# A change to a kernel

A Trainium2 kernel in raw Bass. Each change is traced through the code before it is run; then its result is given, and at the end why.

## The inputs

From the reference program:

~~~python
D_MODEL = 2048
BATCH = 1
SEQ = 256
DEPTH = 1
EPS = 1e-6
D_MIX = D_MODEL
D_CONV = D_MIX // 4
CONV_WIDTH = 31
D_GLA = D_MIX // 2
GLA_HEADS = 4
GLA_DK = D_GLA // 2 // GLA_HEADS
GLA_DV = D_GLA // GLA_HEADS
GLA_KEY = GLA_HEADS * GLA_DK
GLA_RANK = 16
GLA_GATE_NORMALIZER = 16.0
GLA_CHUNK = 64
D_FOX = D_MIX - D_CONV - D_GLA
FOX_HEADS = 4
FOX_DH = D_FOX // FOX_HEADS
FOX_BLOCK = 128
IN_SPLITS = (D_CONV, D_CONV, GLA_KEY, GLA_KEY, D_GLA, D_GLA, GLA_RANK, D_FOX, D_FOX, D_FOX, FOX_HEADS)
D_IN = 2 * D_CONV + 2 * GLA_KEY + 2 * D_GLA + GLA_RANK + 3 * D_FOX + FOX_HEADS
N_GROUPS = 4
EXPERTS_PER_GROUP = 8
D_EXPERT = D_MODEL // 4
TOP_K_INNER = 2
kernel_name = 'hymba_style_conv_gla_fox_hmoe'
_drawn_inputs = setup_inputs
def setup_inputs(seed: int = 0) -> dict:
    key = jax.random.key(seed)
    ks = jax.random.split(key, 24)
    f32 = jnp.float32
    nrm = lambda k, shape, s: jax.random.normal(k, shape, f32) * s
    L = DEPTH
    return {
        'x': nrm(ks[0], (BATCH, SEQ, D_MODEL), 1.0),
        'norm1_g': 1.0 + nrm(ks[1], (L, D_MODEL), 0.02),
        'w_in': nrm(ks[2], (L, D_MODEL, D_IN), D_MODEL ** -0.5),
        'conv_w': nrm(ks[3], (L, CONV_WIDTH, D_CONV), CONV_WIDTH ** -0.5),
        'conv_b': nrm(ks[4], (L, D_CONV), 0.01),
        'conv_ln_g': 1.0 + nrm(ks[5], (L, D_CONV), 0.02),
        'conv_ln_b': nrm(ks[6], (L, D_CONV), 0.01),
        'gla_w2': nrm(ks[7], (L, GLA_RANK, GLA_KEY), GLA_RANK ** -0.5),
        'gla_b2': nrm(ks[8], (L, GLA_KEY), 0.01),
        'gla_norm_g': 1.0 + nrm(ks[9], (L, GLA_DV), 0.02),
        'fox_f_b': 2.0 + nrm(ks[10], (L, FOX_HEADS), 0.5),
        'w_out': nrm(ks[11], (L, D_MIX, D_MODEL), D_MIX ** -0.5),
        'norm2_g': 1.0 + nrm(ks[12], (L, D_MODEL), 0.02),
        'router_group_w': nrm(ks[13], (L, D_MODEL, N_GROUPS), D_MODEL ** -0.5),
        'router_group_b': nrm(ks[14], (L, N_GROUPS), 0.01),
        'router_expert_w': nrm(ks[15], (L, N_GROUPS, D_MODEL, EXPERTS_PER_GROUP), D_MODEL ** -0.5),
        'router_expert_b': nrm(ks[16], (L, N_GROUPS, EXPERTS_PER_GROUP), 0.01),
        'ffn_w_gate': nrm(ks[17], (L, N_GROUPS, EXPERTS_PER_GROUP, D_MODEL, D_EXPERT), D_MODEL ** -0.5),
        'ffn_w_up': nrm(ks[18], (L, N_GROUPS, EXPERTS_PER_GROUP, D_MODEL, D_EXPERT), D_MODEL ** -0.5),
        'ffn_w_down': nrm(ks[19], (L, N_GROUPS, EXPERTS_PER_GROUP, D_EXPERT, D_MODEL), D_EXPERT ** -0.5),
        'final_norm_g': 1.0 + nrm(ks[20], (D_MODEL,), 0.02),
    }
def setup_inputs(seed=0):
    import zlib
    import numpy as np
    out = dict(_drawn_inputs(seed))
    spreads = {}
    factors = {'conv_b': 5.547,
     'conv_ln_g': 17.144,
     'conv_ln_b': 34.989,
     'gla_b2': 24.744,
     'gla_norm_g': 13.041,
     'router_group_b': 14.442,
     'router_expert_b': 14.041,
     'final_norm_g': 8.21,
     'fox_f_b': 3.196,
     'norm2_g': 4.461}
    for name, (base, spread) in spreads.items():
        noise = np.random.default_rng([zlib.crc32(name.encode()), seed]).standard_normal(out[name].shape)
        drawn = base * np.exp(spread * noise) if base else spread * noise
        out[name] = __import__('jax').numpy.asarray(drawn.astype(out[name].dtype))
    for name, factor in factors.items():
        out[name] = (out[name] * factor).astype(out[name].dtype)
    return out
~~~

## The kernel

This version passes the check below. Parts that the changes do not touch are left out, as marked.

~~~python
from contextlib import ExitStack
import concourse.bass as bass
from concourse import mybir
F32 = mybir.dt.float32
I32 = mybir.dt.int32
U32 = mybir.dt.uint32
ALU = mybir.AluOpType
ACT = mybir.ActivationFunctionType
AX_X = mybir.AxisListType.X
P = 128
EPS = 1e-6
NEG = -1e30
def hybrid_layer(nc, x, norm1_g, w_in, conv_w, conv_b, conv_ln_g, conv_ln_b, gla_w2, gla_b2, gla_norm_g,
                 fox_f_b, w_out, norm2_g, router_group_w, router_group_b, router_expert_w, router_expert_b,
                 ffn_w_gate, ffn_w_up, ffn_w_down, final_norm_g, out):
    _, T, D = x.shape
    TT = T // P
    KD = D // P
    _, TAPS, D_CONV = conv_w.shape
    CC = D_CONV // P
    _, RANK, GLA_KEY = gla_w2.shape
    DV = gla_norm_g.shape[1]
    H = GLA_KEY // P
    D_GLA = H * DV
    FH = fox_f_b.shape[1]
    D_FOX = D - D_CONV - D_GLA
    DH = D_FOX // FH
    CHUNK = 64
    NCH = T // CHUNK
    GATE_NORM = 16.0
    _, NG, EPG, _, F = ffn_w_gate.shape
    NE = NG * EPG
    QF = F // P
    COLS = 512
    HALF = KD // 2 * COLS
    NARROW, WIDE = 32, 64
    PER_EXPERT = T // WIDE
    MAX_BLOCKS = NE + 2 * T // WIDE
    assert (TT, KD, CC, H, FH, DH, DV, NE, QF) == (2, 16, 4, 4, 4, P, 2 * P, 32, 4)
    O_CA, O_CG = 0, D_CONV
    O_Q = 2 * D_CONV
    O_K = O_Q + GLA_KEY
    O_V = O_K + GLA_KEY
    O_G = O_V + D_GLA
    O_LOW = O_G + D_GLA
    O_FQ = O_LOW + RANK
    O_FV = O_FQ + 2 * D_FOX
    O_FF = O_FV + D_FOX
# ... lines 49 to 53 left out
    x_v = x[0].rearrange("(tt p) d -> p tt d", p=P)
    out_v = out[0].rearrange("(tt p) d -> p tt d", p=P)
    with ExitStack() as ctx:
        def sb(name, shape, dt=F32):
            return ctx.enter_context(nc.sbuf_tensor(name, shape, dt))
        def sem(name):
            return ctx.enter_context(nc.semaphore(name))
        wbuf = sb("wbuf", [P, 3, 2, HALF])
        y = sb("y", [P, TT, D])
        hT = sb("hT", [P, KD, T])
        mixT = sb("mixT", [P, KD, T])
        ident = sb("ident", [P, P])
        before = sb("before", [P, P])
# ... lines 67 to 74 left out
        NVEC = 4 * CC + DV // P + KD
# ... lines 76 to 84 left out
        arena = sb("arena", [P, 13312])
        at = [0]
        def carve(n):
            at[0] += n
            assert at[0] <= 13312
            return arena[:, at[0] - n:at[0]]
        projT = carve(6 * CC * T)
# ... lines 92 to 102 left out
        w2 = gla_v_flat[:, 768:768 + GLA_KEY]
        lowT = gla_v_flat[:, 1280:1280 + T]
        ftmp = gla_v_flat[:, 1536:2048]
        zneg = k_inv
        zln = gk
        probs = mixT[:, CC:CC + 6, :].rearrange("p a b -> p (a b)").rearrange("p (h c) -> p h c", h=FH)
        probsT = projT[:, 16 * T:22 * T].rearrange("p (h c) -> p h c", h=FH)
        att = projT[:, 16 * T:20 * T].rearrange("p (h c) -> p h c", h=H)
        def state(h, n):
            i = h * (NCH - 1) + n
            return mixT[:, CC + i, :] if i < 8 else projT[:, (12 + i) * T:(13 + i) * T]
# ... lines 114 to 130 left out
        bank = [ctx.enter_context(nc.psum_tensor(f"bank{n}", [P, 512], F32)) for n in range(8)]
        x_in = [sem(f"x_in{t}") for t in range(TT)]
# ... lines 133 to 136 left out
        w_full = [[sem(f"w_full{b}{h}") for h in range(2)] for b in range(3)]
        w_free = [sem(f"w_free{b}") for b in range(3)]
# ... lines 139 to 141 left out
        act_link = sem("act_link")
        sumsq1 = sem("sumsq1")
        mean1 = sem("mean1")
        root1 = sem("root1")
        xs_made = sem("xs_made")
        xs_turned = sem("xs_turned")
        hT_made = sem("hT_made")
        rows_turned = sem("rows_turned")
        vecs_made = sem("vecs_made")
        small_done = sem("small_done")
# ... lines 152 to 160 left out
        used = sem("used")
        proj_done = sem("proj_done")
        proj_read = sem("proj_read")
        gla_ready = sem("gla_ready")
        fq_scaled = sem("fq_scaled")
        sig_made = sem("sig_made")
        scores_done = sem("scores_done")
# ... lines 168 to 237 left out
        root3 = sem("root3")
        out_made = sem("out_made")
        out_stored = sem("out_stored")
        FRONT_ROUNDS = 5
        ss1, ms1, rt1, r1 = (stat[:, 2 * n:2 * n + 2] for n in range(4))
        ss2 = stat[:, 8:16].rearrange("p (t c) -> p t c", t=TT)
        st2, ms2, rt2, r2 = (stat[:, 16 + 2 * n:18 + 2 * n] for n in range(4))
# ... lines 245 to 248 left out
        def rcarve(n):
            ra[0] += n
            return rt[:, ra[0] - n:ra[0]]
# ... lines 252 to 283 left out
        MB = MAX_BLOCKS + 1
        NT = MB + NE
        SIZE = 3 * NT + 3 * MB + 2
        tables_f = rcarve(SIZE)[0:1]
        tables = rcarve(SIZE)[0:1].bitcast(I32)
        B_EXPERT, L_EXPERT = 0, MB
        B_START, L_BLOCKS = NT, NT + MB
        B_LOAD = 2 * NT
        B_OFF = 3 * NT
        B_TOKENS = B_OFF + MB
        B_WIDE = B_TOKENS + MB
        N_BLOCKS, N_LOADS = B_WIDE + MB, B_WIDE + MB + 1
        assert ra[0] <= 1600
        def heads3(ap, inner):
            return ap.rearrange("p (h c) -> p h c", c=inner)
        block = ctx.enter_context(nc.Block())
        @block.sync
        def _(sp):
            for t in range(TT):
                sp.dma_start(y[:, t, :], x_v[:, t, :]).then_inc(x_in[t], 16)
            def load(b, half, src):
                dst = wbuf[:, b, half, :].rearrange("p (k c) -> p k c", k=src.shape[1])
                sp.dma_start(dst, src).then_inc(w_full[b][half], 16)
            chunks = [(w_in_v, off + i * COLS) for i in range(2) for off in (O_CA, O_Q, O_FQ)]
            chunks += [(w_in_v, O_FV), (w_in_v, O_V), (w_in_v, O_V + COLS), (w_in_v, O_G), (w_in_v, O_G + COLS)]
            chunks += [(w_out_v, c * COLS) for c in range(D // COLS)]
            for n, (src, off) in enumerate(chunks):
                if n >= 3:
                    sp.wait_ge(w_free[n % 3], n // 3)
                for half in range(2):
                    load(n % 3, half, src[:, 8 * half:8 * half + 8, off:off + COLS])
            def load_gate_up(e, half):
                ks = slice(8 * half, 8 * half + 8)
                load(half, 0, gate_v[e][:, ks, :])
                load(half, 1, up_v[e][:, ks, :])
            def load_down(e):
                load(2, 0, down_v[e][:, 0:2, :])
                load(2, 1, down_v[e][:, 2:4, :])
            for half in range(2):
                sp.wait_ge(w_free[half], FRONT_ROUNDS)
                load_gate_up(0, half)
            sp.wait_ge(w_free[2], FRONT_ROUNDS)
            load_down(0)
            sp.wait_ge(tables_made, 1)
            loads = sp.value_load(tables[0:1, N_LOADS:N_LOADS + 1], min_val=2, max_val=NE)
            with sp.Fori(1, loads) as j:
                e = sp.value_load(tables[0:1, bass.ds(j + L_EXPERT, 1)], min_val=1, max_val=NE - 1)
                blocks = sp.value_load(tables[0:1, bass.ds(j + L_BLOCKS, 1)], min_val=1, max_val=MAX_BLOCKS)
                sp.wait_ge(gu_half, blocks)
                load_gate_up(e, 0)
                sp.wait_ge(gu_done, blocks)
                load_gate_up(e, 1)
                sp.wait_ge(down_done, blocks)
                load_down(e)
            for t in range(TT):
                sp.wait_ge(out_made, t + 1)
                sp.dma_start(out_v[:, t, :], y[:, t, :]).then_inc(out_stored, 16)
            sp.wait_ge(out_stored, 16 * TT)
        @block.gpsimd
        def _(pool):
            steps = [0]
            def step(ins):
                steps[0] += 1
                ins.then_inc(pool_step, 1)
                pool.wait_ge(pool_step, steps[0])
# ... lines 349 to 373 left out
        def _(act):
            def row(ap):
                return ap.rearrange("a (r p) -> (a r) p", p=P)
            act.dma_start(g1T[:, :], norm1_g[0].rearrange("(p k) -> p k", k=KD)).then_inc(g1_in, 16)
            small = w_in[0].rearrange("(p k) c -> p k c", k=KD)
            act.dma_start(w_small[:, :, 0:FH], small[:, :, O_FF:O_FF + FH]).then_inc(params_in, 16)
            act.dma_start(w_small[:, :, 32:32 + RANK], small[:, :, O_LOW:O_LOW + RANK]).then_inc(params_in, 16)
            act.dma_start(w2[32:32 + RANK, :], gla_w2[0]).then_inc(params_in, 16)
# ... lines 382 to 386 left out
                r0 += n
            act.dma_start(tap_rows, conv_w[0].rearrange("k (r p) -> (k r) p", p=P)).then_inc(params_in, 16)
            act.dma_start(g2T[:, :], norm2_g[0].rearrange("(p k) -> p k", k=KD)).then_inc(params_in, 16)
            links = [0]
            def link(ins):
                links[0] += 1
                ins.then_inc(act_link, 1)
                act.wait_ge(act_link, links[0])
            for t in range(TT):
                act.wait_ge(x_in[t], 16)
                nc.scalar.activation(mixT[:, 8 * t:8 * t + 8, :].rearrange("p a b -> p (a b)"), y[:, t, :],
                                     ACT.Square, accum_out=ss1[:, t:t + 1]).then_inc(sumsq1, 1)
            for t in range(TT):
                act.wait_ge(mean1, t + 1)
                nc.scalar.activation(rt1[:, t:t + 1], ms1[:, t:t + 1], ACT.Sqrt).then_inc(root1, 1)
            act.dma_start(wr[:, :, 0:NG], router_group_w[0].rearrange("(k p) g -> p k g", p=P)).then_inc(router_in, 16)
            for g in range(NG):
                act.dma_start(wr[:, :, NG + EPG * g:NG + EPG * (g + 1)],
                              router_expert_w[0, g].rearrange("(k p) e -> p k e", p=P)).then_inc(router_in, 16)
            act.dma_start(br[:, 0:NG], router_group_b.partition_broadcast(P).rearrange("p a g -> p (a g)")).then_inc(router_in, 16)
            act.dma_start(br[:, NG:NG + NE], router_expert_b.rearrange("a g e -> a (g e)").partition_broadcast(P)
                          .rearrange("p a g -> p (a g)")).then_inc(router_in, 16)
            with act.Fori(0, 2) as i:
                for n in range(3 * CC):
                    if n % CC < CC - 1:
                        act.wait_ge(proj_done, i * (3 * (CC - 1)) + (n // CC * (CC - 1) + n % CC + 1))
                    else:
                        act.wait_ge(w_free[n // CC], i + 1)
                    dst = projT[:, bass.ds(i * (CC * T) + (n // CC * 2 * CC + n % CC) * T, T)]
                    nc.scalar.activation(dst, bank[n % 3][:, 0:T], ACT.Copy).then_inc(proj_read, 1)
            uses = [0]
            def read_proj(dst, func=ACT.Copy):
                n = uses[0]
                chunk = n // TT
                uses[0] += 1
                if n % TT == 0:
                    act.wait_ge(proj_done, 6 * (CC - 1) + chunk + 1)
                else:
                    act.wait_ge(w_free[chunk % 3], 2 + chunk // 3 + 1)
                nc.scalar.activation(dst, bank[n % 3][:, :], func).then_inc(proj_read, 1)
            act.wait_ge(f_abs, 1)
            link(nc.scalar.activation(ftmp[0:FH, 0:T], ftmp[0:FH, 0:T], ACT.Exp))
# ... lines 429 to 441 left out
            for h in range(FH):
                act.wait_ge(max_made, TT * (h + 1))
                for t in range(TT):
                    lo, n = (0, P) if t == 0 else (P, 2 * P)
                    nc.scalar.activation(probs[:, h, lo:lo + n], bank[4 + h][:, lo:lo + n], ACT.Exp,
                                         bias=nmax[:, TT * h + t:TT * h + t + 1],
                                         accum_out=psum_row[:, TT * h + t:TT * h + t + 1]).then_inc(exp_made, 1)
            read_proj(gla_v[:, 0, 0:COLS])
            read_proj(gla_v[:, 1, 0:COLS])
            nc.scalar.activation(conv_y, conv_y, ACT.Sigmoid).then_inc(sig_made, 1)
            for h in range(FH):
                act.wait_ge(pv_done, h + 1)
                nc.scalar.activation(mixT[:, 12 + h, :], bank[4 + h][:, 0:T], ACT.Copy).then_inc(pv_read, 1)
            read_proj(gla_v[:, 0, COLS:2 * COLS])
            read_proj(gla_v[:, 1, COLS:2 * COLS])
# ... lines 457 to 460 left out
            for h in range(H):
                act.wait_ge(gla_o_done, TT * (h + 1))
                for t in range(TT):
# ... lines 464 to 466 left out
                    nc.scalar.activation(k_inv[:, n % 4 * DV:(n % 4 + 1) * DV], bank[4 + h][:, t * DV:(t + 1) * DV], ACT.Square,
                                         accum_out=gss[:, n:n + 1]).then_inc(gla_sq, 1)
            read_proj(gla_g[:, 1, COLS:2 * COLS], ACT.Silu)
            act.wait_ge(conv_centred, 1)
            nc.scalar.activation(conv_u, conv_y, ACT.Square).then_inc(conv_sq, 1)
            act.wait_ge(gla_ms, 1)
            nc.scalar.activation(grt, gms, ACT.Sqrt).then_inc(gla_root, 1)
            act.wait_ge(conv_ve, 1)
            nc.scalar.activation(conv_u[:, 0:T], conv_u[:, 0:T], ACT.Sqrt).then_inc(conv_root, 1)
            act.wait_ge(conv_norm, 1)
            for c in range(CC):
                nc.scalar.activation(mixT[:, c, :], conv_y[:, c * T:(c + 1) * T], ACT.Silu,
                                     scale=lngT[:, c:c + 1], bias=lnbT[:, c:c + 1]).then_inc(conv_out, 1)
            for n in range(H * TT):
                act.wait_ge(og_turned, n + 1)
                for half in range(2):
                    h, t = n // TT, n % TT
                    nc.scalar.activation(mixT[:, CC + 2 * h + half, t * P:(t + 1) * P],
                                         bank[4 + n % 4][:, half * P:(half + 1) * P], ACT.Copy,
                                         scale=gnT[:, half:half + 1]).then_inc(og_made, 1)
            for c in range(D // COLS):
                for t in range(TT):
                    act.wait_ge(y_added, TT * c + t + 1)
                    link(nc.scalar.activation(junk, y[:, t, c * COLS:(c + 1) * COLS], ACT.Square,
                                              accum_out=ss2[:, t, c:c + 1]))
            nc.scalar.activation(junk[:, 0:1], ss2[:, 0, 0:1], ACT.Copy).then_inc(sumsq2, 1)
            act.dma_start(final_g, final_norm_g.rearrange("(a d) -> a d", a=1).partition_broadcast(P)
                          .rearrange("p a d -> p (a d)")).then_inc(final_g_in, 16)
            act.wait_ge(mean2, 1)
            nc.scalar.activation(rt2, ms2, ACT.Sqrt).then_inc(root2, 1)
            act.wait_ge(logitsT_done, 1)
            nc.scalar.activation(logitsT[0:NG + NE, :], bank[3][0:NG + NE, 0:T], ACT.Copy).then_inc(logitsT_made, 1)
            act.wait_ge(h2_made, 1)
            nc.scalar.activation(mixT[:, 0:8, :].rearrange("p a b -> p (a b)"), y[:, 0, :], ACT.Copy,
                                 scale=r2[:, 0:1]).then_inc(h2_made, 1)
            act.wait_ge(r_in, 1)
            for t in range(TT):
                nc.scalar.activation(gexp[:, t, :], glog[:, t, 0:NG], ACT.Exp, bias=gneg[:, t:t + 1],
                                     accum_out=gsum[:, t:t + 1]).then_inc(r_exp, 1)
            act.wait_ge(r_in, 2)
            nc.scalar.activation(eexp, ediff, ACT.Exp).then_inc(r_exp, 1)
            def expert(n, S):
# ... lines 509 to 514 left out
                act.wait_ge(gu_done, n + 1)
                nc.scalar.activation(gu_sb[:, 0:width], bank[4][:, 0:width], ACT.Copy).then_inc(gu_read, 1)
                act.wait_ge(gu_turned, n + 1)
                J = P // S
# ... lines 519 to 535 left out
            for t in range(TT):
                act.wait_ge(y_added, 8 * blocks + 4 * (t + 1))
                nc.scalar.activation(mixT[:, 8 * t:8 * t + 8, :].rearrange("p a b -> p (a b)"), y[:, t, :],
                                     ACT.Square, accum_out=ss3[:, t:t + 1]).then_inc(mean3, 1)
            for t in range(TT):
                act.wait_ge(root3, 2 * t + 1)
                nc.scalar.activation(rt3[:, t:t + 1], ms3[:, t:t + 1], ACT.Sqrt).then_inc(root3, 1)
        @block.vector
        def _(dve):
            links = [0]
            def link(ins):
                links[0] += 1
                ins.then_inc(dve_link, 1)
                dve.wait_ge(dve_link, links[0])
            V = nc.vector
            for t in range(TT):
                dve.wait_ge(sumsq1, t + 1)
                V.tensor_scalar(ms1[:, t:t + 1], ss1[:, t:t + 1], 1.0 / D, EPS, ALU.mult, ALU.add).then_inc(mean1, 1)
            for t in range(TT):
                dve.wait_ge(root1, t + 1)
                link(V.reciprocal(r1[:, t:t + 1], rt1[:, t:t + 1]))
                V.tensor_scalar(mixT[:, 8 * t:8 * t + 8, :].rearrange("p a b -> p (a b)"), y[:, t, :],
                                r1[:, t:t + 1], None, ALU.mult).then_inc(xs_made, 1)
            dve.wait_ge(g1_in, 16)
            for n in range(2 * KD // 4):
                dve.wait_ge(xs_turned, n + 1)
                t, k = n // 4, n % 4 * 4
                ins = V.tensor_tensor(hT[:, k:k + 4, t * P:(t + 1) * P],
                                      bank[n][:, :].rearrange("p (k c) -> p k c", k=4),
                                      g1T[:, k:k + 4].unsqueeze(2).to_broadcast([P, 4, P]), ALU.mult)
                ins.then_inc(proj_read if n < 3 else hT_made, 1)
            dve.wait_ge(rows_turned, 1)
            V.tensor_copy(vecT[:, :], bank[3][:, 0:NVEC])
            V.tensor_copy(tapT[:, :], bank[3][:, P:P + TAPS * CC]).then_inc(vecs_made, 1)
# ... lines 570 to 591 left out
                                           0.0, ALU.mult, ALU.add)
            link(ins)
            V.tensor_copy(last[:, :], cum.rearrange("p (n c) -> p n c", c=CHUNK)[:, :, CHUNK - 1]).then_inc(cum_made, 1)
            dve.wait_ge(proj_read, 3 + 6 * CC)
            V.tensor_scalar(fq, fq, float(DH) ** -0.5, None, ALU.mult).then_inc(fq_scaled, 1)
            dve.wait_ge(grown, 1)
            V.scalar_tensor_tensor(gq, gq, float(P) ** -0.5, k_inv, ALU.mult, ALU.mult).then_inc(used, 1)
# ... lines 599 to 601 left out
            V.tensor_tensor(cum.rearrange("p (n c) -> p n c", c=CHUNK),
                            last[:, :].unsqueeze(2).to_broadcast([P, H * NCH, CHUNK]),
                            cum.rearrange("p (n c) -> p n c", c=CHUNK), ALU.subtract).then_inc(used, 1)
            dve.wait_ge(gla_ready, 1)
            dve.wait_ge(grown, 3)
# ... lines 607 to 670 left out
            V.tensor_tensor(y3, y3, bank[3][:, 0:T].unsqueeze(1).to_broadcast([P, CC, T]),
                            ALU.subtract).then_inc(conv_centred, 1)
            dve.wait_ge(gla_sq, H * TT)
            V.tensor_scalar(gms, gss, 1.0 / DV, EPS, ALU.mult, ALU.add).then_inc(gla_ms, 1)
            dve.wait_ge(conv_var, 1)
            V.tensor_scalar(conv_u[:, 0:T], bank[3][:, 0:T], EPS, None, ALU.add).then_inc(conv_ve, 1)
            dve.wait_ge(gla_root, 1)
            link(V.reciprocal(gr, grt))
            dve.wait_ge(proj_read, 3 + 6 * CC + 10)
            for h in range(H):
                for t in range(TT):
                    n = TT * h + t
# ... lines 683 to 690 left out
            def turned(c):
                for t in range(TT):
                    n = TT * c + t
                    dve.wait_ge(x1_turned, n + 1)
                    V.tensor_tensor(hT[:, 4 * c:4 * c + 4, t * P:(t + 1) * P],
                                    bank[4 + n % 4][:, :].rearrange("p (k c) -> p k c", k=4),
                                    g2nT[:, 4 * c:4 * c + 4].unsqueeze(2).to_broadcast([P, 4, P]),
                                    ALU.mult).then_inc(x1T_made, 1)
            for c in range(D // COLS):
                for t in range(TT):
                    n = TT * c + t
                    if t == 0:
                        dve.wait_ge(wo_done, c + 1)
                    else:
                        dve.wait_ge(w_free[(5 + c) % 3], 2 + (5 + c) // 3 + 1)
                    cols = y[:, t, c * COLS:(c + 1) * COLS]
                    V.tensor_tensor(cols, bank[(34 + n) % 3][:, :], cols, ALU.add).then_inc(y_added, 1)
                if c >= 1:
# ... lines 709 to 739 left out
            for t in range(TT):
                link(V.max(etop[:, t, :], esel[:, t, :]))
                link(V.max_index(eidx[:, t, :], etop[:, t, :], esel[:, t, :]))
            V.tensor_tensor(ediff, etop[:, :, 1], etop[:, :, 0], ALU.subtract).then_inc(r_in, 1)
            link(V.tensor_copy(eidxf, eidx[:, :, 0:2]))
            for t in range(TT):
# ... lines 746 to 769 left out
            link(V.tensor_scalar(current, count[0:NE, 0:MB], bank[1][0:NE, 2 * NE + 2:2 * NE + 3], None,
                                 ALU.is_ge))
            V.tensor_tensor(current, current, passed[:, 0:MB], ALU.subtract).then_inc(passed_made, 1)
            dve.wait_ge(tables_summed, 1)
            V.tensor_copy(tables_f[:, N_BLOCKS:N_LOADS + 1], bank[1][0:1, P + 3 * NT:P + 3 * NT + 2])
# ... lines 775 to 786 left out
            link(V.tensor_scalar(wide_f, wide_f, float(NARROW), None, ALU.is_gt))
            V.tensor_copy(tables, tables_f).then_inc(tables_made, 1)
            link(V.scalar_tensor_tensor(rank, bank[1][:, 0:TT * NE], 1.0, mask, ALU.add, ALU.mult))
            link(V.tensor_scalar(rank, rank, 1.0, None, ALU.subtract))
# ... lines 791 to 806 left out
            def column(base, e, t):
                return base[:, bass.ds(e + t * NE, 1)]
            def select(e, off):
                slots = count[:, bass.ds(off, WIDE)]
                for t in range(TT):
                    ins = V.tensor_scalar(sel[:, t, :], slots, column(rank, e, t), None, ALU.is_equal)
                ins.then_inc(sel_made, 1)
                for t in range(TT):
                    ins = V.tensor_scalar(selw[:, t, :], slots, column(rank, e, t), column(comb, e, t), ALU.is_equal,
                                          ALU.mult)
                ins.then_inc(selw_made, 1)
            def expert(n, S):
                J = P // S
# ... lines 820 to 866 left out
        def _(pe):
# ... lines 868 to 870 left out
            for n in range(2 * KD // 4):
# ... lines 872 to 874 left out
                for i in range(4):
                    ins = nc.tensor.transpose(bank[n][:, i * P:(i + 1) * P], xs[:, t, :, n % 4 * 4 + i], ident[:, :])
                ins.then_inc(xs_turned, 1)
            pe.wait_ge(hT_made, 5)
            with pe.Fori(0, 2) as i:
                for b in range(3):
                    for half in range(2):
                        pe.wait_ge(w_full[b][half], i * 16 + 16)
                    for c in range(CC):
                        n = b * CC + c
                        pe.wait_ge(proj_read, i * (3 * CC) + (n + 1))
                        for k in range(KD):
                            at_k = k % 8 * COLS + c * P
                            ins = mm(bank[n % 3][:, 0:T], wbuf[:, b, k // 8, at_k:at_k + P], hT[:, k, :],
                                     start=(k == 0), stop=(k == KD - 1))
                        ins.then_inc(proj_done if c < CC - 1 else w_free[b], 1)
            uses = [6 * CC]
            loads = [0]
            def tokens(t):
                n = uses[0]
                uses[0] += 1
                b, r = loads[0] % 3, 2 + loads[0] // 3
                if t == 0:
                    for half in range(2):
                        pe.wait_ge(w_full[b][half], 16 * (r + 1))
                pe.wait_ge(proj_read, n + 1)
                for k in range(KD):
                    ins = mm(bank[n % 3][:, :], hT[:, k, t * P:(t + 1) * P],
                             wbuf[:, b, k // 8, k % 8 * COLS:(k % 8 + 1) * COLS], start=(k == 0), stop=(k == KD - 1))
                ins.then_inc(w_free[b] if t else proj_done, 1)
                loads[0] += t
            pe.wait_ge(params_in, 16 * 12)
# ... lines 907 to 912 left out
            ins.then_inc(small_done, 1)
            def mix(n, ks, first=False, last=False):
                c, t = n // TT, n % TT
                b, r = (5 + c) % 3, 2 + (5 + c) // 3
                if first:
                    for half in range(2):
                        pe.wait_ge(w_full[b][half], 16 * (r + 1))
                    if n < 3:
                        pe.wait_ge(proj_read, 3 + 6 * CC + 10 - 2 + n)
                    else:
                        pe.wait_ge(y_added, n - 2)
                for k in ks:
                    ins = mm(bank[(34 + n) % 3][:, :], mixT[:, k, t * P:(t + 1) * P],
                             wbuf[:, b, k // 8, k % 8 * COLS:(k % 8 + 1) * COLS], start=(first and k == ks[0]),
                             stop=(last and k == ks[-1]))
                if last:
                    ins.then_inc(w_free[b] if t else wo_done, 1)
            tokens(0)
            pe.wait_ge(small_read, 1)
# ... lines 932 to 979 left out
            tokens(0)
            def kv(h, n, dst):
                rows = slice(CHUNK * (n % 2), CHUNK * (n % 2) + CHUNK)
                return mm(dst, k_endT[rows, n // 2, h * P:(h + 1) * P], gla_v[rows, n // 2, h * DV:(h + 1) * DV],
                          start=True, stop=True)
            pe.wait_ge(proj_read, 3 + 6 * CC + 6)
            for h in range(H):
                pe.wait_ge(kend_made, h + 1)
                kv(h, 0, bank[4 + h][:, 0:DV])
# ... lines 989 to 1038 left out
            def x1_turn(c):
                for t in range(TT):
                    n = TT * c + t
                    pe.wait_ge(y_added, n + 1)
                    if n >= 4:
                        pe.wait_ge(x1T_made, n - 3)
                    for i in range(4):
                        a = c * COLS + i * P
                        ins = nc.tensor.transpose(bank[4 + n % 4][:, i * P:(i + 1) * P], y[:, t, a:a + P], ident[:, :])
                    ins.then_inc(x1_turned, 1)
            def route(c):
                pe.wait_ge(x1T_made, TT * (c + 1))
                for k in range(4 * c, 4 * c + 4):
                    ins = mm(bank[3][0:NG + NE, 0:T], wr[:, k, :], hT[:, k, :], start=(k == 0), stop=(k == KD - 1))
                return ins
# ... lines 1054 to 1079 left out
            def expert(n, S):
                J = P // S
                groups = S // NARROW
                width = F * S // WIDE
                rounds = FRONT_ROUNDS + pe.value_load(tables[0:1, bass.ds(n + B_LOAD, 1)], min_val=0, max_val=NE - 1)
                h2 = mixT[:, :, :].rearrange("p a b -> p (a b)").rearrange("p (t d j g i) -> p t g j d i", t=TT, j=J,
                                                                          g=groups, i=4)
                pe.wait_ge(sel_made, n + 1)
# ... lines 1088 to 1104 left out
                pe.wait_ge(xTe_made, n + 1)
                for b in range(2):
                    for kind in range(2):
                        pe.wait_ge(w_full[b][kind], rounds * 16 + 16)
                    for k in range(8):
                        for j in range(J):
                            a = k * F + j % (J // 2) * width
                            kk = 8 * b + k
                            ins = mm(bank[4][S * j:S * (j + 1), 0:width], xTe[:, kk * S:(kk + 1) * S],
                                     wbuf[:, b, j // (J // 2), a:a + width], start=(kk == 0), stop=(kk == KD - 1),
                                     skip_group_check=True)
                    ins.then_inc(gu_half if b == 0 else gu_done, 1)
                pe.wait_ge(gu_read, n + 1)
                for b in range(width // P):
                    ins = nc.tensor.transpose(bank[5][:, b * P:(b + 1) * P], gu_sb[:, b * P:(b + 1) * P], ident[:, :])
                ins.then_inc(gu_turned, 1)
                pe.wait_ge(hTe_made, n + 1)
                for q in range(QF):
                    if q % 2 == 0:
                        pe.wait_ge(w_full[2][q // 2], rounds * 16 + 16)
                    for g in range(groups):
                        for j in range(J):
                            a = q % 2 * D + (j * groups + g) * COLS
# ... lines 1128 to 1160 left out
_INS = ['x', 'norm1_g', 'w_in', 'conv_w', 'conv_b', 'conv_ln_g', 'conv_ln_b', 'gla_w2', 'gla_b2', 'gla_norm_g',
        'fox_f_b', 'w_out', 'norm2_g', 'router_group_w', 'router_group_b', 'router_expert_w', 'router_expert_b',
        'ffn_w_gate', 'ffn_w_up', 'ffn_w_down', 'final_norm_g']
def kernel(**inputs):
# ... lines 1165 to 1169 left out
    for name in _INS:
        a = np.ascontiguousarray(inputs[name])
        arrays[f"in_{name}"] = a
        args.append(nc.dram_tensor(f"in_{name}", a.shape, mybir.dt.from_np(a.dtype), kind="ExternalInput").ap())
    out = nc.dram_tensor("result", inputs["x"].shape, F32, kind="ExternalOutput").ap()
# ... lines 1175 to 1178 left out
~~~

## The check

Each version is built for the chip and then run in the instruction-level simulator with its race detector on. The run must end, and the outputs must be finite and agree with the reference within bounds. A version can fail by a data race, a semaphore race, a deadlock, NaN or inf, wrong values, a read of memory that it has not written, or a refusal by the build. The simulator fills memory that was never written with NaN and refuses most reads of bytes that still belong to an earlier tile.

## Change 1, to the kernel above

~~~diff
--- before.py
+++ after.py
@@ -2,6 +2,7 @@
 import concourse.bass as bass
 from concourse import mybir
 F32 = mybir.dt.float32
+F32R = mybir.dt.float32r
 I32 = mybir.dt.int32
 U32 = mybir.dt.uint32
 ALU = mybir.AluOpType
@@ -54,8 +55,12 @@
     x_v = x[0].rearrange("(tt p) d -> p tt d", p=P)
     out_v = out[0].rearrange("(tt p) d -> p tt d", p=P)
     with ExitStack() as ctx:
+        place = {}
         def sb(name, shape, dt=F32):
+            place[name] = -(-nc.sbuf_base // 32) * 32
             return ctx.enter_context(nc.sbuf_tensor(name, shape, dt))
+        def same_place(name, of, start, shape):
+            return nc.alloc_sbuf_tensor_at(name, shape, F32R, offset=place[of] + 4 * start)
         def sem(name):
             return ctx.enter_context(nc.semaphore(name))
         wbuf = sb("wbuf", [P, 3, 2, HALF])
@@ -103,6 +108,12 @@
         w2 = gla_v_flat[:, 768:768 + GLA_KEY]
         lowT = gla_v_flat[:, 1280:1280 + T]
         ftmp = gla_v_flat[:, 1536:2048]
+        x_hi = same_place("x_hi", "mixT", 0, [P, KD, T])
+        x_lo_a = same_place("x_lo_a", "arena", 6 * CC * T + TT * D_FOX + TT * D_GLA + TT * D_GLA // 2, [P, 12, T])
+        x_lo_b = same_place("x_lo_b", "arena", 6 * CC * T, [P, KD - 12, T])
+        w_split = same_place("w_split", "wbuf", 0, [P, 3, 2, HALF])
+        def x_lo(k, n=1):
+            return x_lo_a[:, k:k + n, :] if k < 12 else x_lo_b[:, k - 12:k - 12 + n, :]
         zneg = k_inv
         zln = gk
         probs = mixT[:, CC:CC + 6, :].rearrange("p a b -> p (a b)").rearrange("p (h c) -> p h c", h=FH)
@@ -145,7 +156,7 @@
         root1 = sem("root1")
         xs_made = sem("xs_made")
         xs_turned = sem("xs_turned")
-        hT_made = sem("hT_made")
+        xT_made = sem("xT_made")
         rows_turned = sem("rows_turned")
         vecs_made = sem("vecs_made")
         small_done = sem("small_done")
@@ -161,6 +172,10 @@
         used = sem("used")
         proj_done = sem("proj_done")
         proj_read = sem("proj_read")
+        x_hi_made = sem("x_hi_made")
+        x_lo_made = sem("x_lo_made")
+        w_hi_made = sem("w_hi_made")
+        w_lo_made = sem("w_lo_made")
         gla_ready = sem("gla_ready")
         fq_scaled = sem("fq_scaled")
         sig_made = sem("sig_made")
@@ -238,7 +253,10 @@
         root3 = sem("root3")
         out_made = sem("out_made")
         out_stored = sem("out_stored")
-        FRONT_ROUNDS = 5
+        T_HALVES = 12
+        T_LOADS = T_HALVES // 3
+        W_LOADS = (T_LOADS + 3, 3)
+        FRONT_USES = T_LOADS + 3
         ss1, ms1, rt1, r1 = (stat[:, 2 * n:2 * n + 2] for n in range(4))
         ss2 = stat[:, 8:16].rearrange("p (t c) -> p t c", t=TT)
         st2, ms2, rt2, r2 = (stat[:, 16 + 2 * n:18 + 2 * n] for n in range(4))
@@ -307,9 +325,13 @@
             chunks = [(w_in_v, off + i * COLS) for i in range(2) for off in (O_CA, O_Q, O_FQ)]
             chunks += [(w_in_v, O_FV), (w_in_v, O_V), (w_in_v, O_V + COLS), (w_in_v, O_G), (w_in_v, O_G + COLS)]
             chunks += [(w_out_v, c * COLS) for c in range(D // COLS)]
-            for n, (src, off) in enumerate(chunks):
-                if n >= 3:
-                    sp.wait_ge(w_free[n % 3], n // 3)
+            for j in range(T_HALVES):
+                src, off = chunks[j // 2]
+                if j >= 3:
+                    sp.wait_ge(w_free[j % 3], j // 3)
+                load(j % 3, 0, src[:, 8 * (j % 2):8 * (j % 2) + 8, off:off + COLS])
+            for n, (src, off) in enumerate(chunks[T_HALVES // 2:]):
+                sp.wait_ge(w_free[n % 3], T_LOADS + n // 3)
                 for half in range(2):
                     load(n % 3, half, src[:, 8 * half:8 * half + 8, off:off + COLS])
             def load_gate_up(e, half):
@@ -320,9 +342,9 @@
                 load(2, 0, down_v[e][:, 0:2, :])
                 load(2, 1, down_v[e][:, 2:4, :])
             for half in range(2):
-                sp.wait_ge(w_free[half], FRONT_ROUNDS)
+                sp.wait_ge(w_free[half], FRONT_USES)
                 load_gate_up(0, half)
-            sp.wait_ge(w_free[2], FRONT_ROUNDS)
+            sp.wait_ge(w_free[2], FRONT_USES)
             load_down(0)
             sp.wait_ge(tables_made, 1)
             loads = sp.value_load(tables[0:1, N_LOADS:N_LOADS + 1], min_val=2, max_val=NE)
@@ -375,6 +397,18 @@
             def row(ap):
                 return ap.rearrange("a (r p) -> (a r) p", p=P)
             act.dma_start(g1T[:, :], norm1_g[0].rearrange("(p k) -> p k", k=KD)).then_inc(g1_in, 16)
+            links = [0]
+            def link(ins):
+                links[0] += 1
+                ins.then_inc(act_link, 1)
+                act.wait_ge(act_link, links[0])
+            for t in range(TT):
+                act.wait_ge(x_in[t], 16)
+                nc.scalar.activation(mixT[:, 8 * t:8 * t + 8, :].rearrange("p a b -> p (a b)"), y[:, t, :],
+                                     ACT.Square, accum_out=ss1[:, t:t + 1]).then_inc(sumsq1, 1)
+            for t in range(TT):
+                act.wait_ge(mean1, t + 1)
+                nc.scalar.activation(rt1[:, t:t + 1], ms1[:, t:t + 1], ACT.Sqrt).then_inc(root1, 1)
             small = w_in[0].rearrange("(p k) c -> p k c", k=KD)
             act.dma_start(w_small[:, :, 0:FH], small[:, :, O_FF:O_FF + FH]).then_inc(params_in, 16)
             act.dma_start(w_small[:, :, 32:32 + RANK], small[:, :, O_LOW:O_LOW + RANK]).then_inc(params_in, 16)
@@ -387,18 +421,6 @@
                 r0 += n
             act.dma_start(tap_rows, conv_w[0].rearrange("k (r p) -> (k r) p", p=P)).then_inc(params_in, 16)
             act.dma_start(g2T[:, :], norm2_g[0].rearrange("(p k) -> p k", k=KD)).then_inc(params_in, 16)
-            links = [0]
-            def link(ins):
-                links[0] += 1
-                ins.then_inc(act_link, 1)
-                act.wait_ge(act_link, links[0])
-            for t in range(TT):
-                act.wait_ge(x_in[t], 16)
-                nc.scalar.activation(mixT[:, 8 * t:8 * t + 8, :].rearrange("p a b -> p (a b)"), y[:, t, :],
-                                     ACT.Square, accum_out=ss1[:, t:t + 1]).then_inc(sumsq1, 1)
-            for t in range(TT):
-                act.wait_ge(mean1, t + 1)
-                nc.scalar.activation(rt1[:, t:t + 1], ms1[:, t:t + 1], ACT.Sqrt).then_inc(root1, 1)
             act.dma_start(wr[:, :, 0:NG], router_group_w[0].rearrange("(k p) g -> p k g", p=P)).then_inc(router_in, 16)
             for g in range(NG):
                 act.dma_start(wr[:, :, NG + EPG * g:NG + EPG * (g + 1)],
@@ -406,14 +428,28 @@
             act.dma_start(br[:, 0:NG], router_group_b.partition_broadcast(P).rearrange("p a g -> p (a g)")).then_inc(router_in, 16)
             act.dma_start(br[:, NG:NG + NE], router_expert_b.rearrange("a g e -> a (g e)").partition_broadcast(P)
                           .rearrange("p a g -> p (a g)")).then_inc(router_in, 16)
-            with act.Fori(0, 2) as i:
-                for n in range(3 * CC):
-                    if n % CC < CC - 1:
-                        act.wait_ge(proj_done, i * (3 * (CC - 1)) + (n // CC * (CC - 1) + n % CC + 1))
+            act.wait_ge(xs_turned, 2 * KD // 4)
+            for g in range(4):
+                act.wait_ge(xT_made, 5 + g)
+                nc.scalar.activation(x_hi[:, 4 * g:4 * g + 4, :], hT[:, 4 * g:4 * g + 4, :], ACT.Copy).then_inc(x_hi_made, 1)
+            def split_hi(j):
+                act.wait_ge(w_full[j % 3][0], 16 * (j // 3 + 1))
+                nc.scalar.activation(w_split[:, j % 3, 1, :], wbuf[:, j % 3, 0, :],
+                                     ACT.Copy).then_inc(w_hi_made, 1)
+            split_hi(1)
+            for m in range(T_HALVES // 2):
+                if 2 * m + 2 < T_HALVES:
+                    split_hi(2 * m + 2)
+                for c in range(CC):
+                    if c == CC - 1:
+                        if 2 * m + 3 < T_HALVES:
+                            split_hi(2 * m + 3)
+                        act.wait_ge(w_free[(2 * m + 1) % 3], (2 * m + 1) // 3 + 1)
                     else:
-                        act.wait_ge(w_free[n // CC], i + 1)
-                    dst = projT[:, bass.ds(i * (CC * T) + (n // CC * 2 * CC + n % CC) * T, T)]
-                    nc.scalar.activation(dst, bank[n % 3][:, 0:T], ACT.Copy).then_inc(proj_read, 1)
+                        act.wait_ge(proj_done, m * (CC - 1) + c + 1)
+                    at_t = (m % 3 * 2 + m // 3) * CC + c
+                    nc.scalar.activation(projT[:, at_t * T:(at_t + 1) * T], bank[4 + c][:, 0:T],
+                                         ACT.Copy).then_inc(proj_read, 1)
             uses = [0]
             def read_proj(dst, func=ACT.Copy):
                 n = uses[0]
@@ -422,7 +458,7 @@
                 if n % TT == 0:
                     act.wait_ge(proj_done, 6 * (CC - 1) + chunk + 1)
                 else:
-                    act.wait_ge(w_free[chunk % 3], 2 + chunk // 3 + 1)
+                    act.wait_ge(w_free[chunk % 3], T_LOADS + chunk // 3 + 1)
                 nc.scalar.activation(dst, bank[n % 3][:, :], func).then_inc(proj_read, 1)
             act.wait_ge(f_abs, 1)
             link(nc.scalar.activation(ftmp[0:FH, 0:T], ftmp[0:FH, 0:T], ACT.Exp))
@@ -563,7 +599,18 @@
                 ins = V.tensor_tensor(hT[:, k:k + 4, t * P:(t + 1) * P],
                                       bank[n][:, :].rearrange("p (k c) -> p k c", k=4),
                                       g1T[:, k:k + 4].unsqueeze(2).to_broadcast([P, 4, P]), ALU.mult)
-                ins.then_inc(proj_read if n < 3 else hT_made, 1)
+                ins.then_inc(xT_made, 1)
+            for g in range(4):
+                dve.wait_ge(x_hi_made, g + 1)
+                if g == 0:
+                    dve.wait_ge(xT_made, 2 * KD // 4)
+                V.tensor_tensor(x_lo(4 * g, 4), hT[:, 4 * g:4 * g + 4, :],
+                                x_hi[:, 4 * g:4 * g + 4, :].bitcast(F32),
+                                ALU.subtract).then_inc(x_lo_made, 1)
+            for j in range(1, T_HALVES):
+                dve.wait_ge(w_hi_made, j)
+                V.tensor_tensor(w_split[:, j % 3, 0, :], wbuf[:, j % 3, 0, :], w_split[:, j % 3, 1, :].bitcast(F32),
+                                ALU.subtract).then_inc(w_lo_made, 1)
             dve.wait_ge(rows_turned, 1)
             V.tensor_copy(vecT[:, :], bank[3][:, 0:NVEC])
             V.tensor_copy(tapT[:, :], bank[3][:, P:P + TAPS * CC]).then_inc(vecs_made, 1)
@@ -592,7 +639,7 @@
                                            0.0, ALU.mult, ALU.add)
             link(ins)
             V.tensor_copy(last[:, :], cum.rearrange("p (n c) -> p n c", c=CHUNK)[:, :, CHUNK - 1]).then_inc(cum_made, 1)
-            dve.wait_ge(proj_read, 3 + 6 * CC)
+            dve.wait_ge(proj_read, 6 * CC)
             V.tensor_scalar(fq, fq, float(DH) ** -0.5, None, ALU.mult).then_inc(fq_scaled, 1)
             dve.wait_ge(grown, 1)
             V.scalar_tensor_tensor(gq, gq, float(P) ** -0.5, k_inv, ALU.mult, ALU.mult).then_inc(used, 1)
@@ -676,7 +723,7 @@
             V.tensor_scalar(conv_u[:, 0:T], bank[3][:, 0:T], EPS, None, ALU.add).then_inc(conv_ve, 1)
             dve.wait_ge(gla_root, 1)
             link(V.reciprocal(gr, grt))
-            dve.wait_ge(proj_read, 3 + 6 * CC + 10)
+            dve.wait_ge(proj_read, 6 * CC + 10)
             for h in range(H):
                 for t in range(TT):
                     n = TT * h + t
@@ -702,7 +749,7 @@
                     if t == 0:
                         dve.wait_ge(wo_done, c + 1)
                     else:
-                        dve.wait_ge(w_free[(5 + c) % 3], 2 + (5 + c) // 3 + 1)
+                        dve.wait_ge(w_free[(5 + c) % 3], T_LOADS + (5 + c) // 3 + 1)
                     cols = y[:, t, c * COLS:(c + 1) * COLS]
                     V.tensor_tensor(cols, bank[(34 + n) % 3][:, :], cols, ALU.add).then_inc(y_added, 1)
                 if c >= 1:
@@ -875,29 +922,58 @@
                 for i in range(4):
                     ins = nc.tensor.transpose(bank[n][:, i * P:(i + 1) * P], xs[:, t, :, n % 4 * 4 + i], ident[:, :])
                 ins.then_inc(xs_turned, 1)
-            pe.wait_ge(hT_made, 5)
+            pe.wait_ge(xT_made, 2 * KD // 4)
+            def tile(i, m, half, c, passes):
+                b = (2 * m + half) % 3
+                dst = bank[4 + c][:, 0:T]
+                if half == 0:
+                    if m > 0:
+                        pe.wait_ge(proj_read, i * (3 * CC) + ((m - 1) * CC + c + 1))
+                    elif passes is split and c == 0:
+                        pe.wait_ge(proj_read, i * (3 * CC))
+                for p, (w_part, w_half, x_part) in enumerate(passes):
+                    if c == 0 and len(passes) == 3 and p == 2:
+                        pe.wait_ge(w_lo_made, i * (T_HALVES // 2) + (2 * m + half))
+                    for k in range(8):
+                        at_k = k * COLS + c * P
+                        ins = mm(dst, w_part[:, b, w_half, at_k:at_k + P], x_part(8 * half + k), start=(half == 0 and p == 0 and k == 0),
+                                 stop=(half == 1 and p == len(passes) - 1 and k == 7), skip_group_check=True)
+                if c == CC - 1:
+                    ins.then_inc(w_free[b], 1)
+                elif half == 1:
+                    ins.then_inc(proj_done, 1)
+            split = [(w_split, 1, lambda k: x_hi[:, k, :]), (w_split, 1, lambda k: x_lo(k)[:, 0, :]),
+                     (w_split, 0, lambda k: x_hi[:, k, :])]
+            whole = [(wbuf, 0, lambda k: hT[:, k, :])]
             with pe.Fori(0, 2) as i:
-                for b in range(3):
+                for m in range(3):
                     for half in range(2):
-                        pe.wait_ge(w_full[b][half], i * 16 + 16)
-                    for c in range(CC):
-                        n = b * CC + c
-                        pe.wait_ge(proj_read, i * (3 * CC) + (n + 1))
-                        for k in range(KD):
-                            at_k = k % 8 * COLS + c * P
-                            ins = mm(bank[n % 3][:, 0:T], wbuf[:, b, k // 8, at_k:at_k + P], hT[:, k, :],
-                                     start=(k == 0), stop=(k == KD - 1))
-                        ins.then_inc(proj_done if c < CC - 1 else w_free[b], 1)
+                        if m == 0 and half == 0:
+                            with pe.If(i > 0):
+                                pe.wait_ge(w_hi_made, i * (T_HALVES // 2))
+                                for c in range(CC):
+                                    tile(i, m, half, c, split)
+                            with pe.Else():
+                                pe.wait_ge(w_full[0][0], 16)
+                                for c in range(CC):
+                                    tile(i, m, half, c, whole)
+                            continue
+                        if m == 0:
+                            pe.wait_ge(x_hi_made, 4)
+                            pe.wait_ge(x_lo_made, 4)
+                        pe.wait_ge(w_hi_made, i * (T_HALVES // 2) + (2 * m + half))
+                        for c in range(CC):
+                            tile(i, m, half, c, split)
             uses = [6 * CC]
             loads = [0]
             def tokens(t):
                 n = uses[0]
                 uses[0] += 1
-                b, r = loads[0] % 3, 2 + loads[0] // 3
+                b, r = loads[0] % 3, loads[0] // 3 + 1
                 if t == 0:
                     for half in range(2):
-                        pe.wait_ge(w_full[b][half], 16 * (r + 1))
-                pe.wait_ge(proj_read, n + 1)
+                        pe.wait_ge(w_full[b][half], 16 * (r + (T_LOADS if half == 0 else 0)))
+                pe.wait_ge(proj_read, max(n - 2, 6 * CC))
                 for k in range(KD):
                     ins = mm(bank[n % 3][:, :], hT[:, k, t * P:(t + 1) * P],
                              wbuf[:, b, k // 8, k % 8 * COLS:(k % 8 + 1) * COLS], start=(k == 0), stop=(k == KD - 1))
@@ -913,12 +989,12 @@
             ins.then_inc(small_done, 1)
             def mix(n, ks, first=False, last=False):
                 c, t = n // TT, n % TT
-                b, r = (5 + c) % 3, 2 + (5 + c) // 3
+                b, r = (5 + c) % 3, (5 + c) // 3 + 1
                 if first:
                     for half in range(2):
-                        pe.wait_ge(w_full[b][half], 16 * (r + 1))
+                        pe.wait_ge(w_full[b][half], 16 * (r + (T_LOADS if half == 0 else 0)))
                     if n < 3:
-                        pe.wait_ge(proj_read, 3 + 6 * CC + 10 - 2 + n)
+                        pe.wait_ge(proj_read, 6 * CC + 10 - 2 + n)
                     else:
                         pe.wait_ge(y_added, n - 2)
                 for k in ks:
@@ -982,7 +1058,7 @@
                 rows = slice(CHUNK * (n % 2), CHUNK * (n % 2) + CHUNK)
                 return mm(dst, k_endT[rows, n // 2, h * P:(h + 1) * P], gla_v[rows, n // 2, h * DV:(h + 1) * DV],
                           start=True, stop=True)
-            pe.wait_ge(proj_read, 3 + 6 * CC + 6)
+            pe.wait_ge(proj_read, 6 * CC + 6)
             for h in range(H):
                 pe.wait_ge(kend_made, h + 1)
                 kv(h, 0, bank[4 + h][:, 0:DV])
@@ -1081,7 +1157,7 @@
                 J = P // S
                 groups = S // NARROW
                 width = F * S // WIDE
-                rounds = FRONT_ROUNDS + pe.value_load(tables[0:1, bass.ds(n + B_LOAD, 1)], min_val=0, max_val=NE - 1)
+                load = pe.value_load(tables[0:1, bass.ds(n + B_LOAD, 1)], min_val=0, max_val=NE - 1)
                 h2 = mixT[:, :, :].rearrange("p a b -> p (a b)").rearrange("p (t d j g i) -> p t g j d i", t=TT, j=J,
                                                                           g=groups, i=4)
                 pe.wait_ge(sel_made, n + 1)
@@ -1105,7 +1181,7 @@
                 pe.wait_ge(xTe_made, n + 1)
                 for b in range(2):
                     for kind in range(2):
-                        pe.wait_ge(w_full[b][kind], rounds * 16 + 16)
+                        pe.wait_ge(w_full[b][kind], load * 16 + 16 * (W_LOADS[kind] + 1))
                     for k in range(8):
                         for j in range(J):
                             a = k * F + j % (J // 2) * width
@@ -1121,7 +1197,7 @@
                 pe.wait_ge(hTe_made, n + 1)
                 for q in range(QF):
                     if q % 2 == 0:
-                        pe.wait_ge(w_full[2][q // 2], rounds * 16 + 16)
+                        pe.wait_ge(w_full[2][q // 2], load * 16 + 16 * (W_LOADS[q // 2] + 1))
                     for g in range(groups):
                         for j in range(J):
                             a = q % 2 * D + (j * groups + g) * COLS
~~~

### Trace

1. Hunks in order.
- `F32R` added; `sb` records `place[name]`; `same_place` allocates float32r tensors at fixed offsets.
- Aliases: `x_hi` over all of `mixT`; `x_lo_a` (12·T = 3072 words) at arena word 6144+1024+2048+1024 = 10240; `x_lo_b` (1024 words) at arena word 6144; `w_split` over all of `wbuf`.
- `hT_made` becomes `xT_made`; new `x_hi_made`, `x_lo_made`, `w_hi_made`, `w_lo_made`.
- `T_HALVES=12`, `T_LOADS=4`, `W_LOADS=(7,3)`, `FRONT_USES=7`.
- SP: twelve half-chunk loads into `wbuf[:, j%3, 0]`, then nine full chunks.
- ACT: Square/Sqrt moved ahead of the parameter DMAs; copies make `x_hi` and the weight high part; evacuation from banks 4..7.
- DVE: low parts by subtraction; `proj_read` thresholds drop by 3.
- PE: three-pass matmuls into banks 4..7 with If/Else; new thresholds in `tokens`, `mix`, `kv`, `expert`.

2. Bounds. 10240+3072 = 13312, exactly the arena size. `x_lo_b` covers words 6144..7168, directly after `projT`. Both are in range.

3. Weight semaphores. `w_free[b]` rises once per half at `c == CC - 1`: twelve halves give 4 per buffer. SP for j=3 waits `w_free[0] >= 1` (half 0), for j=11 `w_free[2] >= 3` (half 8). Full chunk n=0 waits 4, n=8 waits `w_free[2] >= 6`. Nine chunks add 3 each: 7 = `FRONT_USES`. `w_full[b][0]` gets 4+3 = 7 loads and `w_full[b][1]` gets 3, equal to `W_LOADS`. `tokens` with loads=0: r=1, waits 80 and 16; `mix` c=0: b=2, r=2, waits 96 and 32 (chunk 5 is buffer 2's second full chunk). The counts agree.

4. `w_hi_made` and `w_lo_made`. ACT splits j=1,2,3,...,11 in that order, so the count j means half j; j=0 uses `whole`. PE waits `i*6 + 2m+half` = j for both. DVE waits `w_hi_made >= j`. Can `split_hi(j)` overwrite slot 1 still read by PE? It waits `w_full[j%3][0] >= 16*(j//3+1)`, and that load waited for `w_free` of half j−3. Ordered. The SP reload over slot 0 follows DVE's write through `w_lo_made` → PE pass 2 → `w_free`. DVE overwrites slot 0 only after ACT's read (`w_hi_made`), and passes 0 and 1 read slot 1 alone.

5. Cycle test. At m=0 ACT runs `split_hi(2)`, waits `proj_done` 1..3 (PE half 1, needing `w_hi`/`w_lo` ≥ 1), then `split_hi(3)` (needs half 0 freed), then `w_free[1] >= 1`. At m=1, `split_hi(4)` needs half 1 freed, done already; PE half 2 c=0 needs `proj_read >= 1`, issued at m=0. At m=5: `w_free[2] >= 4` is half 11. No cycle forms. DVE reaches `rows_turned` only after j=11, whose chain needs PE through half 8 only.

6. Banks 4..7. First write follows `pe.wait_ge(xT_made, 8)`, so DVE has finished its reads. For m>0, half 0 waits `proj_read >= 12i + 4(m−1)+c+1`; for i=1, m=0, c=0 it waits 12, all earlier copies. ACT reads bank 4+c after `proj_done` (3 per chunk, half 1) or `w_free`, while PE writes another bank. Each bank holds one group: `start` at half 0, p=0, k=0, no other start there until the next chunk. Accumulation across halves stands.

7. `proj_read` renumbering. DVE's three increments are gone, so front copies reach 24 and token copies 25..34. `tokens` n=24,25,26 wait 24; n=27 waits 25, the read of bank 0 by n=24. `mix` n=0 writes bank 1, last used by token n=31, whose read is count 32 = 24+8. `kv` waits 30, DVE 34. Each lines up. Destination `at_t` for m=3 is 4+c, equal to the old i=1, n//CC=0 offset.

8. `x_hi` over `mixT`. The PE transposes read `xs` (defined in left-out lines, written as `mixT` by DVE); `act.wait_ge(xs_turned, 8)` precedes the first copy. Group g needs `hT` from n=g and n=4+g; `xT_made >= 5+g` covers both. DVE reads `hT` after its own wait `xT_made >= 8`. PE waits `x_hi_made`, `x_lo_made` ≥ 4. The first later `mixT` writes (`probs`) are on ACT after copy 24, which waited for half 11's last matmul.

9. What lives under `x_lo`? The start formula counts 1024 + 2048 + 1024 words after `projT`; the carves themselves (lines 92 to 102) are left out, as are `tap_rows` and the vector rows. `w2` sits at `gla_v_flat[768:1280]`; if `gla_v_flat` is the 2048 term it spans 7168..9216, clear of both aliases, and the odd half term suggests parameter rows in 9216..10240. That placement cannot be confirmed from the printed lines. GpSimd's writes are also left out.

10. Who writes slot 0 under which name? SP writes `wbuf[:, b, 0]`; ACT reads it as `wbuf`; DVE runs `tensor_tensor(w_split[:, j % 3, 0, :], wbuf[:, j % 3, 0, :], ...)`, reading under one name and writing the same bytes under another, element for element at the same offset. The next SP load rewrites them as `wbuf` before any `wbuf` read. Slot 1 is written as `w_split` before DVE and PE read it, then as `wbuf` by the full loads. `mixT` bytes: later read as `mixT` through `probs`, `state`, and rows 0..15, each written first by the printed ACT lines or by left-out code. `probs` uses 384 columns per head, written lo..lo+n before use. Arena words under `x_lo` are reread as `arena`; a read without a fresh write is not visible in the printed lines.

11. Operand legality. ACT writes float32r to SBUF, DVE writes float32r and reads via `bitcast(F32)`; all 4-byte, offsets multiples of 4. Matmul output is 256 fp32, within one bank. Both operands of split passes are float32r, of `whole` fp32. The Trainium skill, "DMA: Bandwidth & Descriptors", says a float32r destination makes a DMA a cast needing GpSimd; here every DMA targets the F32 name, so that rule is met. Whether the builder accepts a DMA-written fp32 location later consumed as float32r through an alias, or mixed fp32/float32r matmuls in one group (half 0 then half 1 at j=0,1), the Trainium skill does not say.

12. Values. hi·hi + hi·lo + lo·hi drops only lo·lo, which is small; k indices `8*half + k` match the loaded rows.

13. Moved ACT block. It keeps its waits on `x_in`, `mean1`; twelve `params_in` DMAs are unchanged in number. Same-engine neighbours: `split_hi` and bank copies touch disjoint bytes.

14. Weighing. No printed line yields a count mismatch, cycle or unordered access. Open risks are the aliases over unseen carves, ownership checks on overlapping tensors, and a builder refusal around float32r. The riskiest new access is DVE's in-place write of `w_split[:, j%3, 0]`, closed by `dve.wait_ge(w_hi_made, j)` before it and `pe.wait_ge(w_lo_made, ...)` then `w_free` after it. The forecast is a pass, held with moderate confidence.

Verdict before the run: it passes the check (chance of passing: 57 in 100).

### Result

The version passed the check.

## Why change 1 passed

A near version read memory that it had not written, or went out of bounds:

~~~text
RuntimeError: Attempt to read data for sbuf tensor mixT (id: 9) accessed memory that's potentially conflicting with
  - x_hi_49 (line 63, 
~~~

From that version to this one:

~~~diff
--- before.py
+++ after.py
@@ -605,9 +605,10 @@
                 if g == 0:
                     dve.wait_ge(xT_made, 2 * KD // 4)
-                V.tensor_tensor(x_lo(4 * g, 4), hT[:, 4 * g:4 * g + 4, :], mixT[:, 4 * g:4 * g + 4, :],
+                V.tensor_tensor(x_lo(4 * g, 4), hT[:, 4 * g:4 * g + 4, :],
+                                x_hi[:, 4 * g:4 * g + 4, :].bitcast(F32),
                                 ALU.subtract).then_inc(x_lo_made, 1)
             for j in range(1, T_HALVES):
                 dve.wait_ge(w_hi_made, j)
-                V.tensor_tensor(w_split[:, j % 3, 0, :], wbuf[:, j % 3, 0, :], wbuf[:, j % 3, 1, :],
+                V.tensor_tensor(w_split[:, j % 3, 0, :], wbuf[:, j % 3, 0, :], w_split[:, j % 3, 1, :].bitcast(F32),
                                 ALU.subtract).then_inc(w_lo_made, 1)
             dve.wait_ge(rows_turned, 1)
~~~

The easiest place to break was the pair of names over one set of bytes. `same_place("x_hi", "mixT", 0, [P, KD, T])` lays `x_hi` over all of `mixT`, and ACT's Copy writes those bytes as `x_hi[:, 4 * g:4 * g + 4, :]`.

The deciding rule comes from the simulator's message and the check's ownership rule, not from a skill page: the simulator refuses most reads under one tensor of bytes last written under another, until they are rewritten under the one that reads. The near version's subtraction read `mixT[:, 4 * g:4 * g + 4, :]`, and the message reports a `mixT` read conflicting with `x_hi_49`. It names no instruction, but that operand is the one `mixT` read that differs, and every other `mixT` read stands in the version that passed, so it is the read that was refused. `dve.wait_ge(x_hi_made, g + 1)` stands in both versions, so ordering was not at fault.

This version reads `x_hi[:, 4 * g:4 * g + 4, :].bitcast(F32)`: the same bytes under the writer's name. `w_split[:, j % 3, 1, :].bitcast(F32)` does the same for the weights; a failure of the old `wbuf[:, j % 3, 1, :]` read is likely but not run. In the printed lines of the kernel before the change, no second tensor lies over `mixT` or `wbuf`.

Both spellings address identical bytes, so the refusal looks like a checker matter. How float32r rounds and multiplies on the chip is not run.

The trace in hindsight. Step 10 decided it by asking under which name each byte is written, and it closed weight slot 1. It never stated that DVE's subtraction reads `x_hi` under its own name, the line the near version broke; step 11 noted the `bitcast(F32)` only as legality, and step 14 ranked another access riskiest.

Step 5 is false in "needs PE through half 8 only": `split_hi(11)` follows `proj_done >= 15`, raised by half 9's tile c=2. No cycle results, since half 9 needs `w_lo_made >= 9`.

Steps 8, 9 and 10 rested on left-out lines (`xs`, the carves, later `arena` reads). The pass settles those and step 11's float32r doubts for the build and simulator only.

To carry over. When a change lays a second tensor over existing SBUF bytes with `alloc_sbuf_tensor_at`, list every read of those bytes and check that it uses the name of the last writer, with `bitcast` where the dtype differs. A correct semaphore wait does not satisfy the simulator's ownership check.
